# A change to a kernel

A Trainium2 kernel in raw Bass. Each change is traced through the code before it is run; then its result is given, and at the end why.

## The inputs

From the reference program:

~~~python
D_MODEL = 1024
BATCH = 1
SEQ = 256
DEPTH = 4
N_MIXERS = 3
EPS = 1e-6
SB_HEAD_DIM = 64
SB_HEADS = D_MODEL // SB_HEAD_DIM
Q_BLOCK = 128
CHUNK = 128
SG_WIDTH = D_MODEL
SG_GROUPS = 8
SG_HEAD_DIM = SG_WIDTH // SG_GROUPS
SSM_GROUP = 16
SSM_GROUPS = D_MODEL // SSM_GROUP
SSM_STATE = 64
DT_MIN = 1e-3
DT_MAX = 1e-1
D_FF = 2816
CONV_K = 3
N_A = (DEPTH + 2) // 3
N_B = (DEPTH + 1) // 3
N_C = DEPTH // 3
DEPTH_2 = 1
GRID_W = 64
CTX_LEN = 256
ROPE_THETA = 10000.0
V_HEAD_DIM = 128
QK_NOPE_DIM = 128
QK_ROPE_DIM = 64
Q_LORA_RANK = 256
KV_LORA_RANK = 256
MLA_HEADS = D_MODEL // (2 * V_HEAD_DIM)
MLA_WIDTH = MLA_HEADS * V_HEAD_DIM
QK_HEAD_DIM = QK_NOPE_DIM + QK_ROPE_DIM
HGRN_KEY_DIM = 128
HGRN_VAL_DIM = 128
HGRN_HEADS = D_MODEL // (2 * HGRN_VAL_DIM)
HGRN_WIDTH = HGRN_HEADS * HGRN_KEY_DIM
CHUNK_2 = 64
MIX_WIDTH = MLA_WIDTH + HGRN_HEADS * HGRN_VAL_DIM
IN_COLS = sum(IN_SIZES)
D_FF_2 = -(-8 * D_MODEL // (3 * 256)) * 256
_drawn_inputs = setup_inputs
def setup_inputs(seed=0):
    out = dict(first_inputs(seed))
    for name, value in second_inputs(seed + 1).items():
        if name != "x":
            out[name + "_2"] = value
    return out
def setup_inputs(seed=0):
    import zlib
    import numpy as np
    out = dict(_drawn_inputs(seed))
    spreads = {}
    factors = {'sg_norm_g': 2.915,
     'ssm_lam_re': 8.0,
     'ssm_log_dt': 2.725,
     'ssm_b_re': 3.581,
     'ssm_b_im': 3.573,
     'ssm_c_re': 3.613,
     'ssm_c_im': 3.474,
     'ffn_conv_b': 4.426,
     'ctx_2': 4.007,
     'g_norm_mix_2': 3.686,
     'g_norm_ffn_2': 3.736,
     'g_q_norm_2': 8.0,
     'w_uq_2': 2.977,
     'g_kv_norm_2': 8.0,
     'lb_fwd_2': 7.446,
     'lb_bwd_2': 8.0,
     'g_hgrn_norm_2': 8.0}
    for name, (base, spread) in spreads.items():
        noise = np.random.default_rng([zlib.crc32(name.encode()), seed]).standard_normal(out[name].shape)
        drawn = base * np.exp(spread * noise) if base else spread * noise
        out[name] = __import__('jax').numpy.asarray(drawn.astype(out[name].dtype))
    for name, factor in factors.items():
        out[name] = (out[name] * factor).astype(out[name].dtype)
    return out
~~~

## The kernel

This version passes the check below. Parts that the changes do not touch are left out, as marked.

~~~python
from contextlib import ExitStack
import numpy as np
import concourse.bass as bass
from concourse import mybir
F32 = mybir.dt.float32
R32 = mybir.dt.float32r
BF16 = mybir.dt.bfloat16
ALU = mybir.AluOpType
ACT = mybir.ActivationFunctionType
AX = mybir.AxisListType
P = 128
T = 256
D = 1024
KT = D // P
EPS = 1e-6
UNIT = 2048
RING = 3
FF = 2816
FT = FF // P
# ... lines 20 to 39 left out
def quarters(d):
    first, second, whole = slice(0, CH // 2), slice(CH // 2, CH), slice(0, CH)
    return ((first, whole), (second, second)) if d == 0 else ((first, first), (second, whole))
def vector_columns():
    at, n = {}, 0
# ... lines 45 to 49 left out
        at[name] = n
        n += k
    return at, n
VC, NVEC = vector_columns()
GAINS = VC["sg_norm_g"]
CI, CNU, CNO, CON, CMK, CTR, CRT, CTB, CRO = 0, 128, 256, 384, 512, 640, 768, 832, 896
NCST = 960
QHEADS = 4
# ... lines 58 to 64 stand in the diff
        self.s = 0
        self.pp = 0
# ... lines 67 to 74 left out
        self.wide = 0
        self.free = 0
def program(nc, wst, mst, crow, vec, cst, xin, sgw, sgb, sbc, ctxin, ropes, out):
    with ExitStack() as ctx:
# ... lines 79 to 85 left out
        XH = sb("XH", [P, KT, 2 * T], R32)
        XL = sb("XL", [P, KT, 2 * T], R32)
# ... lines 88 to 90 left out
        AR = sb("AR", [P, 20480])
        VEC = sb("VEC", [P, NVEC])
        CST = sb("CST", [P, NCST])
# ... lines 94 to 98 left out
        SM = sb("SM", [P, 512])
        PS = ctx.enter_context(nc.psum_tensor("PS", [P, 8, 512], F32))
        def ar(off, *shape):
            n = int(np.prod(shape))
            v = AR[:, off:off + n]
            if len(shape) == 2:
                return v.rearrange("p (a b) -> p a b", b=shape[1])
            if len(shape) == 3:
                return v.rearrange("p (a b c) -> p a b c", b=shape[1], c=shape[2])
            return v
        ident, negU, negones, ones = (CST[:, o:o + P] for o in (CI, CNU, CNO, CON))
        tril = CST[:, CTR:CTR + P]
        rt = CST[:, CRT:CRT + 64]
        def vcol(name, i):
            return VEC[:, VC[name] + i:VC[name] + i + 1]
# ... lines 114 to 168 left out
        V2 = ar(0, 4, 512)
# ... lines 170 to 173 left out
        QN = ar(6144, QHEADS, T)
# ... lines 175 to 181 stand in the diff
        MW = 12288
# ... lines 183 to 200 stand in the diff
        EL = [SM[:, 80 + 16 * d:96 + 16 * d].rearrange("p (h c) -> p h c", c=4) for d in range(2)]
        names = ["const_in", "vec_in", "x_in", "sg_in", "s5_in", "w_hi", "w_lo", "w_used", "pp_taken",
                 "sq_ready", "norm_sum", "rms_ready", "rstd_ready", "xn_ready", "op_hi", "op_lo", "conv0",
# ... lines 204 to 217 left out
        S = {n: sem(n) for n in names}
# ... lines 219 to 221 left out
        def _(sp):
            sp.dma_start(VEC[:, 0:GAINS], vec[:, 0:GAINS]).then_inc(S["gain_in"], 16)
# ... lines 224 to 227 left out
            sp.dma_start(VEC[:, GAINS:], vec[:, GAINS:]).then_inc(S["vec_in"], 16)
            for u in range(1, RING):
                sp.dma_start(raw[:, u, :], wst[u]).then_inc(w_loaded[u], 16)
            def load(u0, j, it=None):
# ... lines 232 to 234 left out
                if is_mod(before):
                    sp.wait_ge(S["w_used"], before + 1 + step)
# ... lines 237 to 278 left out
        def _(act):
            t = Tally()
            def split_hi(s, it=None):
                u, r = unit_of(s), s % RING
                step = 0 if it is None else it
                act.wait_ge(w_loaded[u % RING], 16 * (u // RING + 1) + 16 * step)
                if s >= RING:
                    act.wait_ge(S["w_used"], unit_of(s - RING) + 1 + RING * step)
                act.activation(whi[:, r, :], raw[:, u % RING, :], ACT.Copy).then_inc(S["w_hi"], 1)
            def ahead(u):
                while t.s < limit(u) and t.s <= split_index(u) + 2:
                    split_hi(t.s)
                    t.s += 1
            def used(u, step=0):
                act.wait_ge(S["w_used"], u + 1 + step)
# ... lines 294 to 495 left out
            def turned(ph):
                if ph == 0:
                    act.wait_ge(S["s5_set"], 1)
                act.wait_ge(S["s5_turned"], ph + 1)
                for ri in range(2):
                    act.activation(BX[ph][ri], PS[:, 2 * ri:2 * ri + 2, :].rearrange("p a (k n) -> p (a k) n", n=P),
                                   ACT.Copy).then_inc(S["s5_b"], 1)
# ... lines 503 to 536 left out
            def last_mixer():
                def wide(n):
                    return 4 + 2 * (n % 2)
                def taken(dst, src, **kw):
                    act.activation(dst, src, ACT.Copy, **kw).then_inc(S["wide_taken"], 1)
                    t.wide += 1
                def step():
                    ahead(t.u)
                    used(t.u)
                    t.u += 1
                act.wait_ge(S["lb_d"], 1)
                act.activation(LBD, LBD, ACT.Exp).then_inc(S["lb_e"], 1)
                for i, (c, n) in enumerate(((CKV, 512), (CQ, T))):
                    step()
                    b = wide(t.wide)
                    if i == 0:
                        taken(c, PS[:, b:b + 2, :])
                    else:
                        taken(c, PS[:, b, :].rearrange("p (a b) -> p a b", a=2))
                    act.wait_ge(S["wide_taken"], t.wide)
                    if i == 1:
                        act.wait_ge(S["csum"], 1)
# ... lines 559 to 572 stand in the diff
                act.activation(QN, PS[:, 0:2, :].rearrange("p a (b c) -> p (a b) c", b=2), ACT.Copy, scale=scale)\
                    .then_inc(S["q_out"], 1)
                act.activation(QR[0:64], PS[0:64, 2:4, :].rearrange("p a (b c) -> p (a b) c", b=2), ACT.Copy,
                               scale=scale).then_inc(S["q_out"], 1)
                ahead(t.u)
                for i in range(4):
                    if i < 3:
                        act.wait_ge(S["kv_part"], i + 1)
                    else:
                        used(t.u)
                    b = wide(t.wide)
# ... lines 584 to 643 stand in the diff
                    act.activation(W2[:, 512 * b:512 * b + 512], PS[:, b, :], ACT.Square).then_inc(S["h_sq"], 1)
                for b in range(2):
                    act.wait_ge(S["h_sum"], b + 1)
                    act.activation(W3[:, 512 * b:512 * b + 512], PS[:, 2 + b, :], ACT.Sqrt, bias=vcol("eps", 0),
                                   scale=1.0 / P).then_inc(S["h_rms"], 1)
                for b in range(2):
                    act.wait_ge(S["h_y"], 3 + b)
                    act.activation(XH[:, 4 + 2 * b:6 + 2 * b, 0:T],
                                   W1[:, 512 * b:512 * b + 512].rearrange("p (h t) -> p h t", h=2), ACT.Copy)\
                        .then_inc(S["op_hi"], 1)
# ... lines 654 to 666 left out
            act.activation(DT, DT, ACT.Exp).then_inc(S["s5_dt"], 1)
# ... lines 668 to 692 left out
        def _(dve):
            t = Tally()
            def split_lo(s, it=None):
                u, r = unit_of(s), s % RING
                step = 0 if it is None else it
                dve.wait_ge(S["w_hi"], s + 1 + RING * step)
                dve.tensor_tensor(wlo[:, r, :], raw[:, u % RING, :], whi[:, r, :].bitcast(F32), ALU.subtract)\
                    .then_inc(S["w_lo"], 1)
            def ahead(u):
                while t.s < limit(u) and t.s <= split_index(u) + 2:
                    split_lo(t.s)
                    t.s += 1
            def used(u):
                dve.wait_ge(S["w_used"], u + 1)
            def low(dst, src, hi, n):
                dve.wait_ge(S["op_hi"], n)
                dve.tensor_tensor(dst, src, hi.bitcast(F32), ALU.subtract).then_inc(S["op_lo"], 1)
# ... lines 710 to 1004 left out
            def link(ins):
                links[0] += 1
                ins.then_inc(S["link"], 1)
                dve.wait_ge(S["link"], links[0])
# ... lines 1009 to 1110 left out
            def last_mixer():
# ... lines 1112 to 1114 left out
                dve.tensor_tensor(LBD[:, :, :, 1], raw_lb[:, :, :, 1], LBM, ALU.subtract).then_inc(S["lb_d"], 1)
# ... lines 1116 to 1123 left out
                for i, (c, r, g) in enumerate(((CKV, RC, "g_kv"), (CQ, RQ, "g_q"))):
                    ahead(t.u)
                    t.u += 1
                    dve.wait_ge(S["crms"], i + 1)
                    dve.reciprocal(r, r).then_inc(S["crinv"], 1)
                    dve.wait_ge(S["crinv"], i + 1)
# ... lines 1130 to 1142 stand in the diff
                    dve.wait_ge(S["rot"], i + 1)
                    ta, tb = (v[:, 0:T] if i == 0 else v.rearrange("p (a b) -> p a b", a=4) for v in RT)
                    link(dve.tensor_tensor(ta, x, cc, ALU.mult))
# ... lines 1146 to 1252 stand in the diff
                            w = cols.stop - cols.start
                            ins = dve.tensor_tensor(a4(ATS[rr, d, c % 2, :])[:, :, cols], a4(PS[rr, 2 + d, 0:256])[:, :, cols],
# ... lines 1255 to 1260 stand in the diff
                    for d in range(2):
                        c = 3 - i if d else i
                        if i < 3:
                            dve.wait_ge(S["su_sum"], 2 * i + d + 1)
                            for h in range(4):
                                ins = dve.scalar_tensor_tensor(
# ... lines 1267 to 1272 stand in the diff
                    dve.wait_ge(S["h_sq"], b + 1)
                    dve.scalar_tensor_tensor(W1[:, 512 * b:512 * b + 512], PS[:, b, :], vcol("g_on", 0),
                                             hg[:, 512 * b:512 * b + 512], ALU.mult, ALU.mult)\
                        .then_inc(S["h_y"], 1)
                for b in range(2):
# ... lines 1278 to 1281 left out
                    dve.tensor_tensor(W1[:, c], W1[:, c], W3[:, c], ALU.mult).then_inc(S["h_y"], 1)
# ... lines 1283 to 1300 left out
            dve.tensor_copy(IDB[:, :], ident).then_inc(S["setup"], 1)
# ... lines 1302 to 1333 left out
        def _(pe):
            t = Tally()
            def product(dst, stat, mov, first, last, **kw):
                (sh, sl), (mh, ml) = stat, mov
                pe.matmul(dst, sh, mh, start=first, stop=False, **kw)
                pe.matmul(dst, sh, ml, start=False, stop=False, **kw)
                return pe.matmul(dst, sl, mh, start=False, stop=last, **kw)
            def w(slot, a, b):
                return whi[:, slot, a:b], wlo[:, slot, a:b]
            def x(k, a=0, b=T):
                return XH[:, k, a:b], XL[:, k, a:b]
# ... lines 1345 to 1367 left out
            def unit_ready(u):
                pe.wait_ge(S["w_lo"], split_index(u) + 1)
                return split_index(u) % RING
# ... lines 1371 to 1541 left out
            def last_mixer():
                def pair():
                    if t.wide == 0:
                        pe.wait_ge(S["pp_taken"], t.pp)
                    if t.wide >= 2:
                        pe.wait_ge(S["wide_taken"], t.wide - 1)
                    t.wide += 1
                    return 4 + 2 * ((t.wide - 1) % 2)
                def unit(kind, first=False):
                    b = pair()
                    slot = unit_ready(t.u)
                    if kind == "tokens":
                        for blk in range(4):
                            for k in range(KT):
                                mm = product(PS[:, b + blk // 2, (blk % 2) * 256:(blk % 2) * 256 + 256],
                                             x(k, blk * P, (blk + 1) * P), w(slot, k * 256, (k + 1) * 256),
                                             k == 0, k == KT - 1)
                    else:
                        n = 2 * T if kind == "both" else T
                        for m in range(2):
                            dst = PS[:, b + m, :] if kind == "both" else PS[:, b, m * T:(m + 1) * T]
                            for k in range(KT):
                                operand(first and m == 0, k)
                                mm = product(dst, w(slot, k * 256 + m * P, k * 256 + m * P + P), x(k, 0, n),
                                             k == 0, k == KT - 1)
                    mm.then_inc(S["w_used"], 1)
                    t.u += 1
                def csum(i, n):
                    pe.wait_ge(S["csq"], i + 1)
                    for k in range(2):
                        mm = pe.matmul(PS[:, i, 0:n], ones, CSQ[:, k, 0:n], start=(k == 0), stop=(k == 1))
# ... lines 1573 to 1583 stand in the diff
                    product(PS[0:64, b, :], w(slot, 64 * k, 64 * k + 64), x(k, 0, 512), k == 0, k == KT - 1)
                pe.wait_ge(S["cnormed"], 4)
                pe.wait_ge(S["crms"], 2)
# ... lines 1587 to 1593 left out
                mm.then_inc(S["w_used"], 1)
# ... lines 1595 to 1597 left out
                for i in range(4):
                    b = pair()
                    for j in range(2):
                        for k in range(2):
# ... lines 1602 to 1604 left out
                            else:
                                blk = 2 * (i - 2) + j
                                lhs, rhs = CKV[:, k, P * blk:P * blk + P], rw[:, D * k + 512:D * k + D]
                            mm = pe.matmul(PS[:, b + j, :], lhs, rhs, start=(k == 0), stop=(k == 1))
# ... lines 1609 to 1615 stand in the diff
                    mm = pe.matmul(PS[0:64, i, :], swap, QR[0:64, 2 * i:2 * i + 2, :], start=True, stop=True)
                mm.then_inc(S["rot"], 1)
                def item(i):
                    if i < 8:
# ... lines 1620 to 1626 stand in the diff
                        pe.matmul(PS[:, i % 2, :], QR[0:64, h, q], KPE[0:64, :], start=False, stop=True)\
                            .then_inc(S["mla_s"], 1)
                    if 1 <= i < 9:
                        j = i - 1
                        pe.wait_ge(S["mla_pn"], j + 1)
                        if j >= 1:
                            pe.wait_ge(S["mla_pt"], j)
                        for k in range(4):
                            mm = pe.transpose(PS[:, 2, k * P:(k + 1) * P], PB[:, j % 2, k * P:(k + 1) * P], ident)
                        mm.then_inc(S["mla_t"], 1)
                    if i >= 2:
                        j = i - 2
                        h = j // 2
                        pe.wait_ge(S["mla_pt"], j + 1)
# ... lines 1641 to 1674 stand in the diff
                for i in range(4):
                    for d in range(2):
                        c = 3 - i if d else i
# ... lines 1678 to 1684 stand in the diff
                                query = slice(tok.start + cols.start, tok.start + cols.stop)
                                mm = pe.matmul(
                                    PS[r.start + rows.start:r.start + rows.stop, 2 + d,
# ... lines 1688 to 1696 stand in the diff
                        c = 3 - i if d else i
                        r = slice(64 * (c % 2), 64 * (c % 2) + 64)
                        tok = slice(CH * c, CH * c + CH)
                        n = 2 * i + d + 1
                        pe.wait_ge(S["at_out"], n)
                        pe.wait_ge(S["s_ready"], n)
# ... lines 1703 to 1719 left out
                pe.wait_ge(S["op_lo"], t.op + 1)
                for part in range(2):
                    for n in range(2):
# ... lines 1723 to 1726 left out
                        for k in range(4 * part, 4 * part + 4):
                            if part and n == 0 and k % 2 == 0:
                                pe.wait_ge(S["op_lo"], t.op + k // 2)
# ... lines 1730 to 1849 left out
            def link(ins):
                links[0] += 1
                ins.then_inc(S["s5_step"], 1)
                pool.wait_ge(S["s5_step"], links[0])
# ... lines 1854 to 1971 left out
    both = np.stack([w_a.reshape(D, FT, P), w_g.reshape(D, FT, P)], axis=2).reshape(D, FT * 2 * P)
# ... lines 1973 to 1979 left out
def kernel(**inputs):
# ... lines 1981 to 1992 left out
    stream = [unit_pairs(a["sb_w_qkv"][0]), unit_pairs(a["sb_w_o"][0]), ffn[0],
# ... lines 1994 to 1997 left out
    col = lambda i, n: unit_pairs(win[:, i:i + n])
    rows = lambda w: w.reshape(-1, P, w.shape[1]).transpose(1, 0, 2).reshape(P, -1)
# ... lines 2000 to 2008 stand in the diff
    cw, cb = a["ffn_conv_w"], a["ffn_conv_b"]
# ... lines 2010 to 2058 left out
~~~

## The check

Each version is built for the chip and then run in the instruction-level simulator with its race detector on. The run must end, and the outputs must be finite and agree with the reference within bounds. A version can fail by a data race, a semaphore race, a deadlock, NaN or inf, wrong values, a read of memory that it has not written, or a refusal by the build. The simulator fills memory that was never written with NaN and refuses most reads of bytes that still belong to an earlier tile. The race detector takes semaphore waits and drains, with what follows from them, as order. Queue order serves between TensorE's matmuls and transposes, except in the row-tile case below; on another engine it does not order a compute instruction's write after an earlier compute instruction's read, whatever the distance. It also counts as data races, when nothing orders them, two engines on one PSUM bank and 32-partition quadrant, reads included; two matmuls from different row tiles of one tiling mode into one bank and quadrant; and two Pool instructions in which different Q7 cores both read or both write the same 16 partitions, the cores being counted from each operand's start partition. A wait on an engine's compute instruction covers its earlier compute instructions. Most reads of SBUF or PSUM bytes last written under another tensor's name are refused, padding included.

## Change 1, to the kernel above

~~~diff
--- before.py
+++ after.py
@@ -58,7 +58,8 @@
 NOPE, ROPE = 128, 64
 CH = 64
 IN0 = STARTS[13]
-RAW_USED = (IN0 + 4, IN0 + 5)
+RAW_USED = (IN0 + 6, IN0 + 7)
+ITEMS, OUT0 = IN0 + 8, IN0 + 14
 class Tally:
     def __init__(self):
         self.u = 0
@@ -175,7 +176,7 @@
         QR = ar(7168, QHEADS, T)
         GK = [ar(8192 + 4096 * d, 2, 4, T) for d in range(2)]
         GL = [ar(10240 + 4096 * d, 2, 4, T) for d in range(2)]
-        HV = ar(16384, 4, 512)
+        HV = ar(0, 4, 512)
         HQ = ar(18432, 4, T)
         HG = ar(19456, 4, T)
         CT = ar(8192, KT, T)
@@ -183,18 +184,20 @@
         CSQ = ar(MW, 2, 512)
         RC = ar(MW + 1024, 512)
         RQ = ar(MW + 1536, T)
-        PB = ar(MW, 2, 512)
-        PT = ar(MW + 1024, 2, 512)
+        PB = ar(4096, 2, 512)
+        PT = ar(5120, 512)
         RP = ar(MW + 2048, 2, T)
         RT = [AR[0:64, MW + 2560:MW + 3584], AR[0:64, 4096:5120]]
-        EQ = [ar(1024 * d, 4, T) for d in range(2)]
-        W1, W2, W3 = (AR[:, 2048 + 1024 * i:3072 + 1024 * i] for i in range(3))
-        M64 = ar(5120, 1024)
+        CB = [ar(o, 4, T) for o in (16384, 2048)]
+        CA1 = [ar(o, 4, T) for o in (17408, 8192)]
+        W1, W2, W3 = AR[:, 3072:4096], AR[:, 4096:5120], AR[:, 18432:19456]
+        M64 = VEC[:, VC["conv"]:VC["conv"] + 512]
         ST = ar(7168, 2, 4, P)
-        ATS = ar(2048, 2, 2, 256)
-        KDS = ar(3072, 2, 512)
+        ATS = ar(12288, 2, 2, 256)
+        KDS = ar(13312, 2, 512)
+        EQ, KA, RS = CB, CA1, CA1
         QA = [GL[d][:, 1] for d in range(2)]
-        KA = [GL[d][:, 0] for d in range(2)]
+        KD = [GL[d][:, 0] for d in range(2)]
         MX, NMX, PSM, PRS = (SM[:, 8 * i:8 * i + 8] for i in range(4))
         LBD = SM[:, 32:48].rearrange("p (d h r) -> p d h r", d=2, h=4)
         LBM, LBS, LBV, OML = (SM[:, 48 + 8 * i:56 + 8 * i].rearrange("p (d h) -> p d h", d=2) for i in range(4))
@@ -559,14 +562,62 @@
                     act.activation(CSQ[:, :, 0:n], c, ACT.Square).then_inc(S["csq"], 1)
                 act.activation(RC, PS[:, 0, :], ACT.Sqrt, bias=vcol("eps", 0), scale=1.0 / 256)\
                     .then_inc(S["crms"], 1)
-                for i in range(2):
+                def gates(d, i):
                     step()
                     b = wide(t.wide)
-                    taken(HV[:, :, 256 * i:256 * i + 256], PS[:, b:b + 2, :].rearrange("p a (c f) -> p (a c) f", c=2))
-                    if i == 0:
-                        act.wait_ge(S["csum"], 2)
-                        act.activation(RQ, PS[:, 1, 0:T], ACT.Sqrt, bias=vcol("eps", 0), scale=1.0 / 256)\
-                            .then_inc(S["crms"], 1)
+                    for s in range(2):
+                        a = act.activation(GK[d][:, s, 2 * i:2 * i + 2, :], PS[:, b:b + 2, s * T:(s + 1) * T], ACT.Copy)
+                    a.then_inc(S["wide_taken"], 1)
+                    t.wide += 1
+                def exps():
+                    act.preload_act_table_set("natural_log_exp_and_others")
+                def item(i):
+                    act.wait_ge(S["mla_mx"], i + 1)
+                    if i >= 2:
+                        act.wait_ge(S["mla_t"], i - 1)
+                    act.activation(PB[:, i % 2, :], PS[:, i % 2, :], ACT.Exp, bias=NMX[:, i:i + 1],
+                                   accum_out=PSM[:, i:i + 1]).then_inc(S["mla_p"], 1)
+                def logs(d):
+                    act.wait_ge(S["f_ready"], d + 1)
+                    act.activation(GL[d], GK[d], ACT.Ln).then_inc(S["lf_ready"], 1)
+                def context_decay(d):
+                    act.wait_ge(S["scan_r"], d + 1)
+                    act.activation(RS[d], RS[d], ACT.Exp).then_inc(S["exp_r"], 1)
+                def decays(d, part):
+                    b, mid = CB[d], GL[d][:, 1]
+                    if part == 0:
+                        act.wait_ge(S["d1_ready"], d + 1)
+                        act.activation(KA[d], mid, ACT.Exp, scale=-1.0).then_inc(S["e1_ready"], 1)
+                        last = 0 if d else CH - 1
+                        act.activation(EL[d], b.rearrange("p h (c t) -> p h c t", c=4)[:, :, :, last], ACT.Exp)\
+                            .then_inc(S["e1_ready"], 1)
+                    if part == 1:
+                        act.wait_ge(S["e1_ready"], 4 * d + 2)
+                        act.activation(mid, mid, ACT.Exp).then_inc(S["e1_ready"], 1)
+                        act.activation(b, b, ACT.Exp).then_inc(S["e1_ready"], 1)
+                    if part == 2:
+                        act.activation(GL[d][:, 0], GL[d][:, 0], ACT.Exp, scale=-1.0).then_inc(S["e2_ready"], 1)
+                gates(0, 0)
+                act.wait_ge(S["csum"], 2)
+                act.activation(RQ, PS[:, 1, 0:T], ACT.Sqrt, bias=vcol("eps", 0), scale=1.0 / 256)\
+                    .then_inc(S["crms"], 1)
+                gates(0, 1)
+                act.wait_ge(S["wide_taken"], 4)
+                act.activation(GK[0], GK[0], ACT.Sigmoid).then_inc(S["sig_ready"], 1)
+                ahead(t.u)
+                exps()
+                logs(0)
+                act.wait_ge(S["cnormed"], 4)
+                gates(1, 0)
+                ahead(t.u)
+                context_decay(0)
+                gates(1, 1)
+                ahead(t.u)
+                for part in range(3):
+                    decays(0, part)
+                act.wait_ge(S["wide_taken"], 6)
+                act.activation(GK[1], GK[1], ACT.Sigmoid).then_inc(S["sig_ready"], 1)
+                exps()
                 step()
                 taken(KPE[0:64], PS[0:64, wide(t.wide), :])
                 scale = float(NOPE + ROPE) ** -0.5
@@ -584,60 +635,40 @@
                     dst = KN if i < 2 else V2
                     taken(dst[:, 2 * (i % 2):2 * (i % 2) + 2, :], PS[:, b:b + 2, :])
                 t.u += 1
-                def item(i):
-                    act.wait_ge(S["mla_mx"], i + 1)
-                    if i >= 2:
-                        act.wait_ge(S["mla_t"], i - 1)
-                    act.activation(PB[:, i % 2, :], PS[:, i % 2, :], ACT.Exp, bias=NMX[:, i:i + 1],
-                                   accum_out=PSM[:, i:i + 1]).then_inc(S["mla_p"], 1)
-                n = 0
-                for i in range(6):
-                    step()
+                split_hi(t.s)
+                t.s += 1
+                act.wait_ge(S["roped"], 2)
+                logs(1)
+                for i in range(9):
+                    if i < 8:
+                        item(i)
+                    if i % 2 == 0 and i:
+                        n = i // 2 - 1
+                        used(ITEMS + n)
+                        dst = HQ if n < 2 else HG
+                        taken(dst[:, 2 * (n % 2):2 * (n % 2) + 2, :],
+                              PS[:, wide(t.wide), :].rearrange("p (a b) -> p a b", a=2))
+                        split_hi(t.s)
+                        t.s += 1
+                    if i == 2:
+                        context_decay(1)
+                    if i >= 6:
+                        decays(1, i - 6)
+                t.u = ITEMS + 4
+                for i in range(2):
+                    used(t.u)
+                    t.u += 1
                     b = wide(t.wide)
-                    if i < 4:
-                        dst = HQ if i < 2 else HG
-                        taken(dst[:, 2 * (i % 2):2 * (i % 2) + 2, :], PS[:, b, :].rearrange("p (a b) -> p a b", a=2))
-                    else:
-                        for s in range(2):
-                            a = act.activation(GK[0][:, s, 2 * (i % 2):2 * (i % 2) + 2, :],
-                                               PS[:, b:b + 2, s * T:(s + 1) * T], ACT.Copy)
-                        a.then_inc(S["wide_taken"], 1)
-                        t.wide += 1
-                    for _ in range(2 if i < 4 else 0):
-                        item(n)
-                        n += 1
+                    taken(HV[:, :, 256 * i:256 * i + 256], PS[:, b:b + 2, :].rearrange("p a (c f) -> p (a c) f", c=2))
+                    if i == 0:
+                        act.activation(HG, HG, ACT.Silu).then_inc(S["hg_ready"], 1)
+                        split_hi(t.s)
+                        t.s += 1
                 act.wait_ge(S["mla_om"], 8)
-                for i in range(2):
-                    step()
-                    b = wide(t.wide)
-                    for s in range(2):
-                        a = act.activation(GK[1][:, s, 2 * i:2 * i + 2, :], PS[:, b:b + 2, s * T:(s + 1) * T], ACT.Copy)
-                    a.then_inc(S["wide_taken"], 1)
-                    t.wide += 1
-                act.activation(HG, HG, ACT.Silu).then_inc(S["hg_ready"], 1)
                 for k in range(4):
                     a = act.activation(XH[:, k, 0:T], QN[:, k, :], ACT.Copy)
                 a.then_inc(S["op_hi"], 1)
-                act.wait_ge(S["wide_taken"], t.wide)
-                for d in range(2):
-                    act.activation(GK[d], GK[d], ACT.Sigmoid).then_inc(S["sig_ready"], 1)
-                act.preload_act_table_set("natural_log_exp_and_others")
-                for d in range(2):
-                    act.wait_ge(S["f_ready"], d + 1)
-                    act.activation(GL[d], GK[d], ACT.Ln).then_inc(S["lf_ready"], 1)
-                for d in range(2):
-                    act.wait_ge(S["scan_r"], d + 1)
-                    act.activation(W1, W1, ACT.Exp).then_inc(S["exp_r"], 1)
-                    act.wait_ge(S["d1_ready"], d + 1)
-                    act.activation(QA[d].rearrange("p h t -> p (h t)"), W2, ACT.Exp).then_inc(S["e1_ready"], 1)
-                    act.activation(EQ[d].rearrange("p h t -> p (h t)"), W1, ACT.Exp).then_inc(S["e1_ready"], 1)
-                    last = 0 if d else CH - 1
-                    act.activation(EL[d], W1.rearrange("p (h c t) -> p h c t", h=4, c=4)[:, :, :, last], ACT.Exp)\
-                        .then_inc(S["e1_ready"], 1)
-                    act.wait_ge(S["e1_ready"], 4 * d + 3)
-                    act.activation(W2, W2, ACT.Exp, scale=-1.0).then_inc(S["e1_ready"], 1)
-                    act.activation(W3, W3, ACT.Exp, scale=-1.0).then_inc(S["e2_ready"], 1)
-                t.u = IN0 + 14
+                t.u = OUT0
                 ahead(t.u)
                 act.wait_ge(S["h_out"], 1)
                 for b in range(2):
@@ -1130,13 +1161,94 @@
                     for k in range(2):
                         dve.scalar_tensor_tensor(c[:, k, :], c[:, k, :], vcol(g, k), r, ALU.mult, ALU.mult)\
                             .then_inc(S["cnormed"], 1)
+                def rates(d):
+                    dve.wait_ge(S["sig_ready"], d + 1)
+                    for h in range(4):
+                        g = GK[d][:, :, h, :]
+                        ins = dve.tensor_scalar(g, g, OML[:, d, h:h + 1], LBV[:, d, h:h + 1], ALU.mult, ALU.add)
+                    ins.then_inc(S["f_ready"], 1)
+                def maximum(i):
+                    dve.wait_ge(S["mla_s"], i + 1)
+                    link(dve.reduce_max(MX[:, i:i + 1], PS[:, i % 2, :], AX.X))
+                    dve.tensor_scalar(NMX[:, i:i + 1], MX[:, i:i + 1], -1.0, None, ALU.mult).then_inc(S["mla_mx"], 1)
+                def weights(j):
+                    dve.wait_ge(S["mla_p"], j + 1)
+                    link(dve.reciprocal(PRS[:, j:j + 1], PSM[:, j:j + 1]))
+                    dve.tensor_scalar(PB[:, j % 2, :], PB[:, j % 2, :], PRS[:, j:j + 1], None, ALU.mult)\
+                        .then_inc(S["mla_pn"], 1)
+                def turned(j):
+                    dve.wait_ge(S["mla_t"], j + 1)
+                    dve.tensor_copy(PT, PS[:, 2, :]).then_inc(S["mla_pt"], 1)
+                def mixed(j):
+                    dve.wait_ge(S["mla_o"], j + 1)
+                    dve.tensor_copy(QN[:, j // 2, (j % 2) * P:(j % 2 + 1) * P], PS[:, 3, 0:P]).then_inc(S["mla_om"], 1)
+                def context_sums(d, part):
+                    if part == 0:
+                        dve.wait_ge(S["lf_ready"], d + 1)
+                        link(dve.tensor_scalar(GK[d], GK[d], -1.0, 1.0, ALU.mult, ALU.add))
+                    for h in (2 * part, 2 * part + 1):
+                        for half in range(2):
+                            lo = P * ((1 - half) if d == 0 else half)
+                            first = lo + P - 1 if d == 0 else lo
+                            before = first + 1 if d == 0 else first - 1
+                            init = RS[d][:, h, before:before + 1] if half else 0.0
+                            g, o = GL[d][:, 1, h, lo:lo + P], RS[d][:, h, lo:lo + P]
+                            if d == 0:
+                                g, o = g[:, ::-1], o[:, ::-1]
+                            link(dve.tensor_tensor_scan(o, ones, g, init, ALU.mult, ALU.add))
+                    if part == 1:
+                        dve.tensor_tensor(RS[d], RS[d], GL[d][:, 1], ALU.subtract).then_inc(S["scan_r"], 1)
+                def context_keys(d):
+                    dve.wait_ge(S["exp_r"], d + 1)
+                    dve.tensor_tensor(GK[d][:, 1], GK[d][:, 1], RS[d], ALU.mult).then_inc(S["kw_ready"], 1)
+                    dve.wait_ge(S["kw_ready"], d + 1)
+                def chunk_sums(d):
+                    for h in range(0, 4, 2):
+                        o, l = (v[:, h:h + 2, :].rearrange("p h t -> p (h t)") for v in (CB[d], GL[d][:, 0]))
+                        if d:
+                            o, l = o[:, ::-1], l[:, ::-1]
+                        ins = dve.tensor_tensor_scan(o, M64, l, 0.0, ALU.mult, ALU.add)
+                    link(ins)
+                def differences(d):
+                    b = CB[d].rearrange("p h (c t) -> p (h c) t", t=CH)
+                    mid, end = (CH // 2, 0) if d else (CH // 2 - 1, CH - 1)
+                    for tt, at in ((GL[d][:, 1], mid), (GL[d][:, 0], end)):
+                        ins = dve.tensor_tensor(tt.rearrange("p h (c t) -> p (h c) t", t=CH), b,
+                                                b[:, :, at:at + 1].broadcast_to([P, 16, CH]), ALU.subtract)
+                        if at == mid:
+                            link(ins)
+                    ins.then_inc(S["d1_ready"], 1)
+                def queries(d):
+                    dve.wait_ge(S["e1_ready"], 4 * d + 4)
+                    dve.wait_ge(S["wide_taken"], 13)
+                    link(dve.tensor_tensor(QA[d], QA[d], HQ, ALU.mult))
+                    link(dve.tensor_tensor(EQ[d], EQ[d], HQ, ALU.mult))
+                def keys(d):
+                    dve.wait_ge(S["e2_ready"], d + 1)
+                    link(dve.tensor_tensor(KA[d], KA[d], GK[d][:, 0], ALU.mult))
+                    dve.tensor_tensor(KD[d], KD[d], GK[d][:, 0], ALU.mult).then_inc(S["qk_ready"], 1)
+                    dve.wait_ge(S["qk_ready"], d + 1)
+                link(dve.memset(M64, 1.0))
+                link(dve.memset(M64.rearrange("p (a b) -> p a b", b=CH)[:, :, 0:1], 0.0))
+                rates(0)
                 ahead(t.u)
                 t.u += 1
+                context_sums(0, 0)
+                context_sums(0, 1)
                 ahead(t.u)
                 t.u += 1
+                chunk_sums(0)
+                context_keys(0)
+                differences(0)
+                ahead(t.u)
+                t.u += 1
+                rates(1)
+                keys(0)
                 cos, sin = RP[0:64, 0, :], RP[0:64, 1, :]
                 def b4(v):
                     return v.unsqueeze(1).broadcast_to([64, 4, T])
+                ahead(t.u)
+                t.u += 1
                 for i, (x, rot, cc, ss) in enumerate((
                         (KPE[0:64, 0:T], PS[0:64, 2, 0:T], cos, sin),
                         (QR[0:64], PS[0:64, 0:2, :].rearrange("p a (b c) -> p (a b) c", b=2), b4(cos), b4(sin)))):
@@ -1146,107 +1258,45 @@
                     link(dve.tensor_tensor(tb, rot, ss, ALU.mult))
                     dve.tensor_tensor(x, ta, tb, ALU.add).then_inc(S["roped"], 1)
                     dve.wait_ge(S["roped"], i + 1)
-                def item(i):
+                for i in range(10):
                     if i < 8:
-                        dve.wait_ge(S["mla_s"], i + 1)
-                        link(dve.reduce_max(MX[:, i:i + 1], PS[:, i % 2, :], AX.X))
-                        dve.tensor_scalar(NMX[:, i:i + 1], MX[:, i:i + 1], -1.0, None, ALU.mult)\
-                            .then_inc(S["mla_mx"], 1)
+                        maximum(i)
+                    if i >= 2:
+                        mixed(i - 2)
                     if 1 <= i < 9:
-                        j = i - 1
-                        dve.wait_ge(S["mla_p"], j + 1)
-                        link(dve.reciprocal(PRS[:, j:j + 1], PSM[:, j:j + 1]))
-                        dve.tensor_scalar(PB[:, j % 2, :], PB[:, j % 2, :], PRS[:, j:j + 1], None, ALU.mult)\
-                            .then_inc(S["mla_pn"], 1)
-                        dve.wait_ge(S["mla_t"], j + 1)
-                        dve.tensor_copy(PT[:, j % 2, :], PS[:, 2, :]).then_inc(S["mla_pt"], 1)
-                    if i >= 2:
-                        j = i - 2
-                        dve.wait_ge(S["mla_o"], j + 1)
-                        dve.tensor_copy(QN[:, j // 2, (j % 2) * P:(j % 2 + 1) * P], PS[:, 3, 0:P])\
-                            .then_inc(S["mla_om"], 1)
-                n = 0
-                for i in range(6):
-                    ahead(t.u)
-                    t.u += 1
-                    for _ in range(2 if i < 4 else 1):
-                        item(n)
-                        n += 1
-                for i in range(2):
-                    ahead(t.u)
-                    t.u += 1
-                dve.wait_ge(S["op_hi"], t.op + 1)
-                dve.wait_ge(S["mla_om"], 8)
-                for k in range(4):
-                    ins = dve.tensor_tensor(XL[:, k, 0:T], QN[:, k, :], XH[:, k, 0:T].bitcast(F32), ALU.subtract)
-                ins.then_inc(S["op_lo"], 1)
-                link(dve.memset(M64, 1.0))
-                link(dve.memset(M64.rearrange("p (a b) -> p a b", b=CH)[:, :, 0:1], 0.0))
-                for d in range(2):
-                    dve.wait_ge(S["sig_ready"], d + 1)
-                    for h in range(4):
-                        g = GK[d][:, :, h, :]
-                        ins = dve.tensor_scalar(g, g, OML[:, d, h:h + 1], LBV[:, d, h:h + 1], ALU.mult, ALU.add)
-                    ins.then_inc(S["f_ready"], 1)
-                for d in range(2):
-                    dve.wait_ge(S["lf_ready"], d + 1)
-                    link(dve.tensor_scalar(GK[d], GK[d], -1.0, 1.0, ALU.mult, ALU.add))
-                    t1 = W1.rearrange("p (h t) -> p h t", h=4)
-                    for h in range(4):
-                        for half in range(2):
-                            lo = P * ((1 - half) if d == 0 else half)
-                            first = lo + P - 1 if d == 0 else lo
-                            before = first + 1 if d == 0 else first - 1
-                            init = t1[:, h, before:before + 1] if half else 0.0
-                            g, o = GL[d][:, 1, h, lo:lo + P], t1[:, h, lo:lo + P]
-                            if d == 0:
-                                g, o = g[:, ::-1], o[:, ::-1]
-                            link(dve.tensor_tensor_scan(o, ones, g, init, ALU.mult, ALU.add))
-                    dve.tensor_tensor(t1, t1, GL[d][:, 1], ALU.subtract).then_inc(S["scan_r"], 1)
-                    dve.wait_ge(S["exp_r"], d + 1)
-                    dve.tensor_tensor(GK[d][:, 1], GK[d][:, 1], t1, ALU.mult).then_inc(S["kw_ready"], 1)
-                    dve.wait_ge(S["kw_ready"], d + 1)
-                    g = GL[d][:, 0].rearrange("p h t -> p (h t)")
-                    if d == 0:
-                        link(dve.tensor_tensor_scan(W1, M64, g, 0.0, ALU.mult, ALU.add))
-                    else:
-                        link(dve.tensor_tensor_scan(W1[:, ::-1], M64, g[:, ::-1], 0.0, ALU.mult, ALU.add))
-                    b = W1.rearrange("p (c t) -> p c t", t=CH)
-                    mid, end = (CH // 2, 0) if d else (CH // 2 - 1, CH - 1)
-                    for tt, at in ((W2, mid), (W3, end)):
-                        ins = dve.tensor_tensor(tt.rearrange("p (c t) -> p c t", t=CH), b,
-                                                b[:, :, at:at + 1].broadcast_to([P, 16, CH]), ALU.subtract)
-                        if at == mid:
-                            link(ins)
-                    ins.then_inc(S["d1_ready"], 1)
-                    dve.wait_ge(S["e1_ready"], 4 * d + 4)
-                    dve.wait_ge(S["e2_ready"], d + 1)
-                    link(dve.tensor_tensor(QA[d], QA[d], HQ, ALU.mult))
-                    link(dve.tensor_tensor(EQ[d], EQ[d], HQ, ALU.mult))
-                    link(dve.tensor_tensor(KA[d], W2.rearrange("p (h t) -> p h t", h=4), GK[d][:, 0], ALU.mult))
-                    dve.tensor_tensor(GK[d][:, 0], W3.rearrange("p (h t) -> p h t", h=4), GK[d][:, 0], ALU.mult)\
-                        .then_inc(S["qk_ready"], 1)
-                    dve.wait_ge(S["qk_ready"], d + 1)
+                        turned(i - 1)
+                    if i < 8:
+                        weights(i)
+                    if i < 2:
+                        context_sums(1, i)
+                    if i == 2 or i % 2 and i > 1:
+                        split_lo(t.s)
+                        t.s += 1
+                    if i == 4:
+                        context_keys(1)
+                        chunk_sums(1)
+                    if i == 5:
+                        differences(1)
+                    if i == 6:
+                        queries(0)
+                queries(1)
+                keys(1)
                 kwt = W1, W2
                 for d in range(2):
                     dve.wait_ge(S["kwt"], d + 1)
-                    dve.tensor_copy(kwt[d], PS[:, 4 + 2 * d:6 + 2 * d, :].rearrange("p a b -> p (a b)"))\
+                    dve.tensor_copy(kwt[d], PS[:, 2 * d:2 * d + 2, :].rearrange("p a b -> p (a b)"))\
                         .then_inc(S["kwt_out"], 1)
-                for d in range(2):
-                    dve.wait_ge(S["s0_sum"], d + 1)
-                    dve.tensor_copy(ST[:, d].rearrange("p h v -> p (h v)"), PS[:, 2 + d, :])\
-                        .then_inc(S["s_ready"], 1)
-                t.u = IN0 + 14
-                ahead(t.u)
+                t.u = OUT0
+                split_lo(t.s)
+                t.s += 1
                 link(dve.memset(ATS, 0.0))
                 n = 0
                 for i in range(4):
                     for d in range(2):
                         c = 3 - i if d else i
                         r = slice(64 * (c % 2), 64 * (c % 2) + 64)
-                        n += 1
                         mask = CST[r, CTB:CTB + CH] if d else tril[r, r]
-                        dve.wait_ge(S["at_sum"], n)
+                        dve.wait_ge(S["at_sum"], n + d + 1)
                         a4 = lambda v: v.rearrange("p (h t) -> p h t", h=4)
                         for rows, cols in quarters(d):
                             rr = slice(r.start + rows.start, r.start + rows.stop)
@@ -1255,6 +1305,15 @@
                                                     mask[rows, cols].unsqueeze(1).broadcast_to([CH // 2, 4, w]),
                                                     ALU.mult)
                         ins.then_inc(S["at_out"], 1)
+                    if i == 0:
+                        for d in range(2):
+                            dve.wait_ge(S["s0_sum"], d + 1)
+                            dve.tensor_copy(ST[:, d].rearrange("p h v -> p (h v)"), PS[:, 6 + d, :])\
+                                .then_inc(S["s_ready"], 1)
+                    for d in range(2):
+                        c = 3 - i if d else i
+                        r = slice(64 * (c % 2), 64 * (c % 2) + 64)
+                        n += 1
                         if i < 3:
                             dve.wait_ge(S["kd_sum"], n)
                             dve.tensor_copy(KDS[r, d, :], PS[r, 4 + d, :]).then_inc(S["kd_out"], 1)
@@ -1267,6 +1326,10 @@
                                     ST[:, d, h, :], ST[:, d, h, :], EL[d][:, h, c:c + 1],
                                     PS[:, 6 + d, h * P:(h + 1) * P], ALU.mult, ALU.add)
                             ins.then_inc(S["s_ready"], 1)
+                dve.wait_ge(S["op_hi"], t.op + 1)
+                for k in range(4):
+                    ins = dve.tensor_tensor(XL[:, k, 0:T], QN[:, k, :], XH[:, k, 0:T].bitcast(F32), ALU.subtract)
+                ins.then_inc(S["op_lo"], 1)
                 dve.wait_ge(S["hg_ready"], 1)
                 hg = HG.rearrange("p h t -> p (h t)")
                 for b in range(2):
@@ -1573,11 +1636,13 @@
                     mm.then_inc(S["csum"], 1)
                 unit("both", True)
                 t.op += KT
+                unit("one")
                 csum(0, 512)
-                unit("one")
-                unit("tokens")
+                unit("both")
                 csum(1, T)
-                unit("tokens")
+                unit("both")
+                for i in range(2):
+                    unit("both")
                 b = pair()
                 slot = unit_ready(t.u)
                 for k in range(KT):
@@ -1609,7 +1674,7 @@
                     mm.then_inc(S["kv_part"] if i < 3 else S["w_used"], 1)
                 t.u += 1
                 pe.wait_ge(S["q_out"], 2)
-                pe.wait_ge(S["wide_taken"], 5)
+                pe.wait_ge(S["wide_taken"], 7)
                 swap = CST[0:64, CRO:CRO + 64]
                 pe.matmul(PS[0:64, 2, 0:T], swap, KPE[0:64, 0:T], start=True, stop=True).then_inc(S["rot"], 1)
                 for i in range(2):
@@ -1620,7 +1685,7 @@
                         h, q = i // 2, slice((i % 2) * P, (i % 2 + 1) * P)
                         if i == 0:
                             pe.wait_ge(S["roped"], 2)
-                            pe.wait_ge(S["wide_taken"], 9)
+                            pe.wait_ge(S["wide_taken"], 11)
                         if i >= 2:
                             pe.wait_ge(S["mla_p"], i - 1)
                         pe.matmul(PS[:, i % 2, :], QN[:, h, q], KN[:, h, :], start=True, stop=False)
@@ -1641,34 +1706,43 @@
                         if j >= 1:
                             pe.wait_ge(S["mla_om"], j)
                         for k in range(4):
-                            mm = pe.matmul(PS[:, 3, 0:P], V2[:, k, h * P:(h + 1) * P],
-                                           PT[:, j % 2, k * P:(k + 1) * P], start=(k == 0), stop=(k == 3))
+                            mm = pe.matmul(PS[:, 3, 0:P], V2[:, k, h * P:(h + 1) * P], PT[:, k * P:(k + 1) * P],
+                                           start=(k == 0), stop=(k == 3))
                         mm.then_inc(S["mla_o"], 1)
-                n = 0
-                for i in range(6):
-                    unit("one" if i < 4 else "both")
-                    for _ in range(2 if i < 4 else 1):
-                        item(n)
-                        n += 1
-                for i in range(2):
-                    unit("both")
-                pe.wait_ge(S["wide_taken"], t.wide)
+                for i in range(10):
+                    item(i)
+                    if i < 8:
+                        if i % 2 == 0:
+                            b = pair()
+                            slot = unit_ready(t.u)
+                        for k in range(KT):
+                            m = i % 2
+                            mm = product(PS[:, b, m * T:(m + 1) * T], w(slot, k * 256 + m * P, k * 256 + m * P + P), x(k),
+                                         k == 0, k == KT - 1)
+                        if i % 2:
+                            mm.then_inc(S["w_used"], 1)
+                            t.u += 1
+                unit("tokens")
+                pe.wait_ge(S["mla_om"], 8)
                 for d in range(2):
                     pe.wait_ge(S["kw_ready"], d + 1)
                     for blk in range(2):
                         for h in range(4):
-                            mm = pe.transpose(PS[:, 4 + 2 * d + blk, h * P:(h + 1) * P],
+                            mm = pe.transpose(PS[:, 2 * d + blk, h * P:(h + 1) * P],
                                               GK[d][:, 1, h, blk * P:(blk + 1) * P], ident)
                     mm.then_inc(S["kwt"], 1)
-                kwt = W1, W2
-                for d in range(2):
-                    pe.wait_ge(S["kwt_out"], d + 1)
-                    for h in range(4):
-                        for blk in range(2):
-                            mm = pe.matmul(PS[:, 2 + d, h * P:(h + 1) * P],
-                                           kwt[d][:, blk * 512 + h * P:blk * 512 + (h + 1) * P],
-                                           HV[:, 2 + blk, h * P:(h + 1) * P], start=(blk == 0), stop=(blk == 1))
-                    mm.then_inc(S["s0_sum"], 1)
+                unit("tokens")
+                def start_states():
+                    kwt = W1, W2
+                    pe.wait_ge(S["wide_taken"], t.wide)
+                    for d in range(2):
+                        for h in range(4):
+                            for blk in range(2):
+                                mm = pe.matmul(PS[:, 6 + d, h * P:(h + 1) * P],
+                                               kwt[d][:, blk * 512 + h * P:blk * 512 + (h + 1) * P],
+                                               HV[:, 2 + blk, h * P:(h + 1) * P], start=(blk == 0), stop=(blk == 1))
+                        mm.then_inc(S["s0_sum"], 1)
+                pe.wait_ge(S["kwt_out"], 2)
                 kw = dict(skip_group_check=True)
                 for b in range(2):
                     pe.matmul(PS[:, b, :], ZB[:, 0:P], ZB[:, :], start=True, stop=False, **kw)
@@ -1678,7 +1752,7 @@
                         r = slice(64 * (c % 2), 64 * (c % 2) + 64)
                         tok = slice(CH * c, CH * c + CH)
                         if i == 0:
-                            pe.wait_ge(S["s_ready"], 2)
+                            pe.wait_ge(S["qk_ready"], 2)
                         for h in range(4):
                             for rows, cols in quarters(d):
                                 key = slice(tok.start + rows.start, tok.start + rows.stop)
@@ -1688,9 +1762,15 @@
                                        h * CH + cols.start:h * CH + cols.stop],
                                     KA[d][:, h, key], QA[d][:, h, query], start=True, stop=True)
                         mm.then_inc(S["at_sum"], 1)
+                    if i == 0:
+                        start_states()
+                    for d in range(2):
+                        c = 3 - i if d else i
+                        r = slice(64 * (c % 2), 64 * (c % 2) + 64)
+                        tok = slice(CH * c, CH * c + CH)
                         if i < 3:
                             for h in range(4):
-                                mm = pe.matmul(PS[r, 4 + d, h * P:(h + 1) * P], GK[d][:, 0, h, tok], ident,
+                                mm = pe.matmul(PS[r, 4 + d, h * P:(h + 1) * P], KD[d][:, h, tok], ident,
                                                start=True, stop=True)
                             mm.then_inc(S["kd_sum"], 1)
                     for d in range(2):
@@ -2000,9 +2080,9 @@
     uq = wuq.reshape(256, 4, 192)
     uq = _np.concatenate([uq[:, :, :NOPE].reshape(256, -1), uq[:, :, NOPE:].reshape(256, -1)], axis=1)
     ukv = wukv.reshape(256, 4, 2, P).transpose(0, 2, 1, 3).reshape(256, D)
-    stream += [col(256, 256), col(0, 256), col(1088, 512),
+    stream += [col(256, 256), col(0, 256), col(2112, 512), col(2624, 512),
                _np.concatenate([rows(win[:, 512:576]), rows(uq)], axis=1)[None], rows(ukv)[None],
-               col(576, 512), col(1600, 512), col(2112, 512), col(2624, 512),
+               col(576, 512), col(1600, 512), col(1088, 512),
                unit_pairs(a["w_out_2"][0]), unit_ffn(a["w_up_2"][0], a["w_gate_2"][0], a["w_down_2"][0])]
     stream.append(_np.zeros((1, P, UNIT), _np.float32))
     stream = _np.concatenate(stream)
~~~

### Trace

1. Hunks in order.
   - Constants: `RAW_USED` becomes IN0+6/7, with `ITEMS` = IN0+8 and `OUT0` = IN0+14.
   - AR map: `HV` 0..2048, `PB` 4096..5120, `PT` 5120..5632, `CB` at 16384 and 2048, `CA1` at 17408 and 8192, `W1` 3072, `W2` 4096, `W3` 18432, `ATS` 12288, `KDS` 13312. `M64` moves into VEC. `KD` is new.
   - ScalarE: gates, sigmoids, logs and decays move before and into the attention items. `HV` comes last, and the `HG` Silu sits inside the `HV` loop.
   - VectorE: the same work becomes functions spread over ten items.
   - TensorE: unit order, `wide_taken` thresholds 7 and 11, half units per item, `kwt` in banks 0-3, start states in banks 6-7, and a split chunk loop.
   - Host: the stream order.

2. Does the stream match the units? The new order is kv, q, four gate halves (2112, 2624), rope+uq, ukv, 576, 1600, 1088. TensorE runs both, one, both ×4, unit 6, unit 7, four halves-by-item, tokens ×2. Units 8-11 are HQ and HG, 12-13 are HV. They match.

3. Are the `wide_taken` counts right? With zero-based pair indices, CKV is 0, CQ 1, gates 2-5, KPE 6, kv 7-10, HQ 11-12, HG 13-14, HV 15-16. KPE taken gives 7, kv gives 11, HQ gives 13, and everything gives 17. The waits for 7, 11, 13 and `t.wide` = 17 agree.

4. Can the items deadlock? At item 2, TensorE runs item(2), then needs w_lo for unit 9. VectorE at i=2 does maximum(2), mixed(0), turned(1) and weights(2), all fed by item(2) and by ScalarE item(2), then `split_lo`. At item 6, pair index 14 waits for 13, given by ScalarE i=4, whose `used(ITEMS + 1)` needs items 2-3. At the last trips, tokens unit 12 (pair 15) waits for 14, given at ScalarE i=6. No cycle is visible; `limit` and `split_index` are left out.

5. Is the single `PT` overwritten too early? VectorE at i does mixed(i-2), which waits for `mla_o` ≥ i-1, then turned(i-1). At i=2, `mla_o` ≥ 1 precedes turned(1); at i=8, `mla_o` ≥ 7 precedes turned(7). That wait closes it. `PB` slot i%2 is reused after `mla_t` ≥ i-1.

6. Do the aliases hold?
   - `RS[1]` at 8192 is `GK[0][:, 0]`, last read by keys(0), which ends with a `qk_ready` wait.
   - The declaration of `KN` is left out. If it lies at 2048..4096, `CB[1]` covers heads 0-1. chunk_sums(1) at i=4 follows `mla_s` ≥ 5, so items 0-3 are done.
   - `HV` over `V2`: ScalarE writes after `used(12)`, and that unit comes after item 9 on TensorE.
   - `ATS` and `KDS` over `GK[1]`: the memset follows keys(1) and `kwt` ≥ 2.
   - `GL[1]` over `RP`/`RT`: logs(1) follows `roped` ≥ 2.
   - `M64` takes 512 columns from "conv". That group's width is left out.

7. Are the decays ordered? Per d, `e1_ready` rises by KA, EL, mid and b, four in all. The in-place exps wait for 4d+2, and queries waits for 4d+4. `EQ` reads `CB` after that. The final exp of `GL[d][:, 0]` reads what VectorE wrote under `d1_ready`. All closed.

8. Are the PSUM banks safe? `kwt` in banks 0-3 follows `mla_om` ≥ 8, which follows the last score, exp and copy reads. Score products into banks 2-3 follow `kwt_out` ≥ 2. Start states in banks 6-7 and `kd` in 4-5 follow `wide_taken` ≥ 17. VectorE waits for `at_sum` n+d+1, which is 1,2 then 3,4, ending 7,8, matching the increments.

9. Are ScalarE's reads of its own results waited for? The sigmoids have `wide_taken` ≥ 4 and ≥ 6. The squares have `act.wait_ge(S["wide_taken"], t.wide)`. The new line is `act.activation(HG, HG, ACT.Silu).then_inc(S["hg_ready"], 1)`, with no such wait in front. Does another wait carry the order?

10. The second half of HG, `HG[:, 2:4, :]`, is written by `taken` at i=8, n=3, reading pair 14 and raising `wide_taken` to 15. ScalarE instructions between that write and the Silu:
    - `split_hi` for index 13 or 14 waits for a load and for `w_used` of an old unit, 11 at the latest, finished before the take.
    - `decays(1, 2)`: `part == 2` holds no wait.
    - `used(t.u)` with t.u = 12 waits for `w_used` ≥ 13.
    - the take of HV's first half.

11. What does `w_used` ≥ 13 cover? Unit 12 is pair 15. `pair()` enters with t.wide = 15 and does `pe.wait_ge(S["wide_taken"], t.wide - 1)`, that is 14. Fourteen takes include HG's first half (pair 13), not its second. The wait for 15 belongs to unit 13, which ScalarE first meets through `used(13)` at i=1, after the Silu. The load route does not help either: the w_hi of that `split_hi` comes after the take, but its raw buffer was freed by earlier splits, and ScalarE waits on nothing issued in answer to it.

12. Did the old code have this gap? There, HG takes were pairs 11 and 12 (CKV, CQ, two HV, KPE and four kv before HQ at 9-10). The Silu came after `used` of pair 16, which TensorE began after `wide_taken` ≥ 15. The order was carried through TensorE. Moving the Silu up to the first HV take lost it.

13. Does queue order serve? The Trainium skill's "VectorE: DVE Perf Modes" page reports that a same-engine read after write without a semaphore can be stale, and includes a ScalarE accumulator output read by the next op. The programming rules of the check count only waits and drains as order outside TensorE. The Silu reads `HG[:, 2:4]` and also writes it, so both accesses conflict with the take.

14. Remaining places, briefly. The XH writes from QN follow `used(13)` and `mla_om` ≥ 8. XL is written after `op_hi`. W3 over HQ follows the queries. No further fault shows.

15. Weighing: the unprinted width of "conv" is an uncertainty, but nothing printed shows a fault there. The missing order between the fourth HQ/HG take (`wide_taken` = 15) and the Silu exists on every schedule. The forecast is a data race on HG's upper half on ScalarE.

Verdict before the run: it fails with a data race (chance of passing: 13 in 100).

### Result

The version failed with a data race.

~~~text
RaceCondition: Single-core race (core 0)
READ(AR) without proper synchronization with prior op WRITE(AR) which is Activation instruction #827, but this READ is only synchronized with Activation instructions through #824.
Prior Instruction I-1742 : ACT Activation wait:S[w_used]>=208 out=[dt.float32@AR_set+19968:[[20480, 128], [1, 512]]] in=[dt.float32@PS_set+2048:[[4096, 128], [1, 512]], 0, 1, 0] func=ActivationFunctionType.Copy  update:S[wide_taken]++1
Current Instruction I-1749 : ACT Activation out=[dt.float32@AR_set+19456:[[20480, 128], [1, 1024]]] in=[dt.float32@AR_set+19456:[[20480, 128], [1, 1024]], 0, 1, 0] func=ActivationFunctionType.Silu  update:S[hg_ready]++1
~~~

## Trying a fix

Steps 9 to 12 found this. #827 (I-1742) is the fourth HQ/HG take, at AR offset 19968, the upper half of HG; the Silu, I-1749, starts at 19456 and is ordered only through #824. It needs `wide_taken` at 15 before it.

~~~diff
--- before.py
+++ after.py
@@ -662,4 +662,5 @@
                     taken(HV[:, :, 256 * i:256 * i + 256], PS[:, b:b + 2, :].rearrange("p a (c f) -> p (a c) f", c=2))
                     if i == 0:
+                        act.wait_ge(S["wide_taken"], t.wide - 1)
                         act.activation(HG, HG, ACT.Silu).then_inc(S["hg_ready"], 1)
                         split_hi(t.s)
~~~

At the Silu `t.wide` is 16, so the wait asks for 15, the increment of the HG take itself. Both the read and the write of the Silu then follow it. All fifteen takes are already issued on ScalarE, so no cycle can form. What stays open is what the race hid: the later chunk loop, and the 512 columns of "conv" that `M64` overwrites. The printed waits there look complete, so a pass is likely. Chance of passing: 85 in 100.

The patched version passed the check.

The patched version passed, so the added wait closes the reported race and no later fault shows in the simulator; it was not run on a chip. It cures the fault: 15 is the increment of the take itself, and the Silu stays at its new place beside the first `HV` take. By the printed lines the Silu could instead stand after `used(13)` at i=1, since TensorE opens that unit's pair only after `wide_taken` ≥ 15; that version was not run.

## Why change 1 failed

The deciding rule is in the stated check: outside TensorE, queue order does not order a read after an earlier write; only waits and drains do. Before the change the Silu followed `step()` for pair 16, which TensorE opened at 15, and that covered both `HG` takes, pairs 11 and 12. The Trainium skill's "VectorE: DVE Perf Modes" page reports stale same-engine reads, and one intervening DVE op removing them. Here several ScalarE instructions intervene, so harm on a chip is unclear.

The trace in hindsight. The forecast was right, and by the real cause. Steps 10 and 11 decided it, and the recount of the old pairs in step 12 also holds.

The index in "`split_hi` for index 13" and the remark on its raw buffer rest on left-out lines. So do the width of "conv" for `M64`, the place of `KN`, and `limit` in step 4. The pass of the patched version, with only one wait added, bears out for the simulator that none of these, nor the aliases and counts of steps 4 to 8, hides a fault that the check finds.

To carry over. When a ScalarE operation is moved ahead of a later unit's `used` wait, recount which takes that wait really covers. With two alternating bank pairs, opening a pair proves takes only up to two pairs before it, so the immediately preceding take needs its own wait, an explicit drain, or another chain of waits that covers it.
